# A change to a kernel

A Trainium2 kernel in Tile. Each change is traced through the code before it is run; then its result is given, and at the end why.

## The inputs

From the reference program:

~~~python
D_MODEL = 1024
BATCH = 1
SEQ = 1024
DEPTH = 1
CTX_LEN = 256
GRID_W = 64
N_MIXERS = 3
ALPHA = (2 * DEPTH) ** 0.25
BETA = (8 * DEPTH) ** -0.25
LN_EPS = 1e-6
RMS_EPS = 1e-6
N_MOD = 6
FFN_HIDDEN = -(-8 * D_MODEL // (3 * 256)) * 256
POOL_WINDOWS = (2, 4, 8, 16)
N_POOL_GROUPS = len(POOL_WINDOWS)
POOL_GROUP_DIM = D_MODEL // N_POOL_GROUPS
HGRN_HEAD_DIM = 128
HGRN_HEADS = D_MODEL // HGRN_HEAD_DIM
HGRN_CHUNK = 64
NA_HEAD_DIM = 64
NA_HEADS = D_MODEL // NA_HEAD_DIM
NA_ROWS = 8
NA_COLS = 16
NA_QBLOCK = 16
NA_KBAND = 32
N_POOL_LAYERS = len(range(0, DEPTH, N_MIXERS))
N_HGRN_LAYERS = len(range(1, DEPTH, N_MIXERS))
N_NA_LAYERS = len(range(2, DEPTH, N_MIXERS))
DEPTH_2 = 2
EPS = 1e-6
DA_HEADS = 8
DA_QK_DIM = 64
DA_V_DIM = 2 * DA_QK_DIM
DA_WIDTH = DA_HEADS * DA_V_DIM
Q_BLOCK = 128
ML_HEADS = 4
ML_QK_DIM = 128
ML_V_DIM = 256
ML_WIDTH = ML_HEADS * ML_V_DIM
ML_CHUNK = 128
CONV_WIDTH = 4
SG_GROUPS = 8
SG_CHUNK = 128
SG_WIDTH = 2 * D_MODEL
def setup_inputs(seed=0):
    out = dict(first_inputs(seed))
    for name, value in second_inputs(seed + 1).items():
        if name != "x":
            out[name + "_2"] = value
    return out
def setup_inputs(seed=0):
    import zlib
    import numpy as np
    out = dict(_drawn_inputs(seed))
    spreads = {}
    factors = {'pool_scale': 8.0,
     'l0_b_igate_2': 64.0,
     'l0_conv_b_2': 4.337,
     'l0_lambda_k2_2': 7.049,
     'l1_sg_norm_g_2': 3.525}
    for name, (base, spread) in spreads.items():
        noise = np.random.default_rng([zlib.crc32(name.encode()), seed]).standard_normal(out[name].shape)
        drawn = base * np.exp(spread * noise) if base else spread * noise
        out[name] = __import__('jax').numpy.asarray(drawn.astype(out[name].dtype))
    for name, factor in factors.items():
        out[name] = (out[name] * factor).astype(out[name].dtype)
    return out
~~~

## The kernel

This version passes the check below. Parts that the changes do not touch are left out, as marked.

~~~python
import math
from contextlib import ExitStack
import numpy as np
import concourse.bacc as bacc
import concourse.bass as bass
import concourse.tile as tile
from concourse import mybir
from concourse.bass_utils import run_bass_kernel_spmd
F32 = mybir.dt.float32
F32R = mybir.dt.float32r
BF16 = mybir.dt.bfloat16
AF = mybir.ActivationFunctionType
ALU = mybir.AluOpType
AX = mybir.AxisListType
PSUM = bass.MemoryType.PSUM
DRAM = bass.MemoryType.DRAM
P = 128
S = 1024
D = 1024
KD = D // P
NT = S // P
F = 2816
NF = F // P
ALPHA = 2.0 ** 0.25
EPS = 1e-6
WINDOWS = (2, 4, 8, 16)
PAD = 8
LAM_INIT = 0.8 - 0.6 * math.exp(-0.3 * 0)
ML_SCALE = 4.0 * math.sqrt(128.0)
E_Q, E_K, E_V, E_Z = 0, 1024, 2048, 3072
E_MQ, E_MK, E_MV, E_G, E_MO, E_MZ = 4096, 4608, 5120, 6144, 6152, 7176
C_ID, C_U, C_FAC, C_CNT, NCONST = 0, 128, 256, 288, 352
# ... lines 33 to 45 left out
R_C, R_SC1, R_G1, R_SH2, R_SC2, R_G2, R_LG, R_LB, R_CW, R_CB, R_DG, R_MG, R_SG, NROWS = (
    0, 8, 16, 24, 32, 40, 48, 56, 64, 96, 104, 105, 107, 123)
def visit(j, n):
    if j < n - 2:
        return [(j, t) for t in range(NT)]
    if j < n - 1:
        return []
    return [(g, t) for half in range(2) for g in (n - 2, n - 1) for t in range(4 * half, 4 * half + 4)]
def build(tc, A, out, dbg=None):
# ... lines 55 to 57 left out
    const = es.enter_context(tc.tile_pool(name="const", bufs=1))
    dram = es.enter_context(tc.tile_pool(name="dram", bufs=1, space=DRAM))
    htp = es.enter_context(tc.tile_pool(name="htp", bufs=1))
    wp = es.enter_context(tc.tile_pool(name="wp", bufs=2))
    ps = es.enter_context(tc.tile_pool(name="ps", bufs=2, space=PSUM))
    def dtile(name, shape):
        if name in dbg:
            return dbg[name]
        return dram.tile(shape, F32, name=name, tag=name)
# ... lines 67 to 73 left out
    accp_ = accp.enter_context(tc.tile_pool(name="accp", bufs=1, side="right"))
    acc = [accp_.tile([P, D], F32, name=f"acc{t}", tag=f"acc{t}") for t in range(NT)]
    g2row = accp_.tile([P, D], F32, name="g2row")
    rows = const.tile([P, P], F32, name="rows", tag="dg", bufs=2)
    nc.vector.memset(rows, 0.0)
    nc.gpsimd.dma_start(out=rows[R_C:R_C + 8, :], in_=A["c"].rearrange("o (k p) -> (o k) p", p=P))
    cst = const.tile([P, NCONST], F32, name="cst")
# ... lines 81 to 83 left out
    ident = cst[:, C_ID:C_ID + P]
    upper = cst[:, C_U:C_U + P]
    identb = const.tile([P, P], BF16, name="identb")
    maskb = const.tile([P, P], BF16, name="maskb")
# ... lines 88 to 91 left out
    mhalf = const.tile([P, 8], F32, name="mhalf")
    nc.vector.memset(mhalf, -0.5)
    junk = const.tile([P, S], BF16, name="junk")
    ones = const.tile([P, P], F32, name="ones")
    nc.vector.memset(ones, 1.0)
    def rsqrt(o, v):
        nc.gpsimd.tensor_tensor(out=o, in0=v, in1=mhalf[:v.shape[0], :v.shape[1]], op=ALU.pow)
    class HT:
        def __init__(self, name):
            self.hi = [htp.tile([P, KD, 512], F32R, name=f"{name}_hi{h}", tag=f"hi{h}") for h in range(2)]
            self.lo = [htp.tile([P, KD, 512], F32R, name=f"{name}_lo{h}", tag=f"lo{h}") for h in range(2)]
    def load_w(srcs, scale=None):
        hi = wp.tile([P, KD, 256], F32R, name="whi", tag="whi")
        lo = wp.tile([P, KD, 256], F32R, name="wlo", tag="wlo")
        for kk in range(2):
            raw = wp.tile([P, 4, 256], F32, name="wraw", tag="wraw", bufs=3)
# ... lines 108 to 118 left out
    def load_wo(src, j, scale=None, row=None):
        hi = wp.tile([P, 2, D], F32R, name="wohi", tag="whi")
        lo = wp.tile([P, 2, D], F32R, name="wolo", tag="wlo")
        for b in range(2):
            raw = wp.tile([P, D], F32, name="wraw", tag="wraw", bufs=3)
            nc.sync.dma_start(out=raw, in_=src[(2 * j + b) * P:(2 * j + b + 1) * P, :])
            if row is not None:
                nc.gpsimd.tensor_tensor(out=raw, in0=raw, in1=row, op=ALU.mult)
            if scale is None:
                nc.scalar.activation(out=hi[:, b, :], in_=raw, func=AF.Copy)
                nc.vector.tensor_tensor(out=lo[:, b, :], in0=raw, in1=hi[:, b, :].bitcast(F32), op=ALU.subtract)
            else:
                sc = scale(2 * j + b)
                nc.scalar.activation(out=hi[:, b, :], in_=raw, func=AF.Identity, scale=sc)
                nc.vector.scalar_tensor_tensor(out=lo[:, b, :], in0=raw, scalar=sc, in1=hi[:, b, :].bitcast(F32),
                                               op0=ALU.mult, op1=ALU.subtract)
        return hi, lo
    def t_unit(o, w, c0, ht, half, c=P):
        whi, wlo = w
        for k in range(KD):
            a, b = whi[:, k, c0:c0 + c], wlo[:, k, c0:c0 + c]
            nc.tensor.matmul(o, lhsT=a, rhs=ht.hi[half][:, k, :], start=(k == 0), stop=False)
            nc.tensor.matmul(o, lhsT=a, rhs=ht.lo[half][:, k, :], start=False, stop=False)
            nc.tensor.matmul(o, lhsT=b, rhs=ht.hi[half][:, k, :], start=False, stop=(k == KD - 1))
    def n_unit(o, w, ht, t):
        whi, wlo = w
        h, ts = t // 4, slice((t % 4) * P, (t % 4 + 1) * P)
        for k in range(KD):
            a, b = ht.hi[h][:, k, ts], ht.lo[h][:, k, ts]
            nc.tensor.matmul(o, lhsT=a, rhs=whi[:, k, :], start=(k == 0), stop=False)
            nc.tensor.matmul(o, lhsT=a, rhs=wlo[:, k, :], start=False, stop=False)
            nc.tensor.matmul(o, lhsT=b, rhs=whi[:, k, :], start=False, stop=(k == KD - 1))
    def n_product(w, ht, evac):
        for pr in range(4):
            o = ps.tile([P, 2, 256], F32, name="mm", tag="mm")
            for i in range(2):
                n_unit(o[:, i, :], w, ht, 2 * pr + i)
            evac(pr, o)
    def split_into(ht, t, src, tmp, pool_lo):
        h, ts = t // 4, slice((t % 4) * P, (t % 4 + 1) * P)
        for d in range(2):
            tp = ps.tile([P, 4, P], F32, name="tp", tag="x")
# ... lines 161 to 169 left out
            else:
                nc.scalar.activation(out=hi, in_=tp, func=AF.Copy)
                nc.vector.tensor_tensor(out=lo, in0=tp, in1=hi.bitcast(F32), op=ALU.subtract)
    def bcast(dst, src):
        nc.sync.dma_start(out=dst, in_=src.partition_broadcast(P))
    mw, mb = A["mod_w"][0], A["mod_b"]
    def put_rows(r, src):
        nc.gpsimd.dma_start(out=rows[r:r + src.shape[0], :], in_=src)
    v8 = lambda ap: ap.rearrange("o (k p) -> (o k) p", p=P)
    v1 = lambda ap: ap.rearrange("(k p) -> k p", p=P)
    put_rows(R_SC1, v8(mb[:, D:6 * D]))
    put_rows(R_LG, v8(A["ln_g"][0, 0:1, :]))
    put_rows(R_LB, v8(A["ln_b"][0, 0:1, :]))
# ... lines 183 to 187 left out
    tp = ps.tile([P, 8], F32, name="tp", tag="x")
    nc.tensor.transpose(tp, rows[0:8, :], ident[0:8, 0:8])
    s_c = const.tile([P, KD], F32, name="s_c")
    nc.scalar.activation(out=s_c, in_=tp, func=AF.Silu)
    cols = const.tile([P, P], F32, name="cols")
    tp = ps.tile([P, P], F32, name="tp", tag="x")
    nc.tensor.transpose(tp, rows, ident)
    nc.vector.tensor_copy(cols, tp)
    wog = const.tile([P, 3], F32, name="wog")
    nc.vector.tensor_scalar(out=wog[:, 0:1], in0=cols[:, R_DG:R_DG + 1], scalar1=0.5 * (1.0 - LAM_INIT),
                            scalar2=None, op0=ALU.mult)
    nc.vector.tensor_scalar(out=wog[:, 1:3], in0=cols[:, R_MG:R_MG + 2], scalar1=0.5, scalar2=None, op0=ALU.mult)
    with tc.tile_pool(name="st", bufs=1) as st:
        r4 = wp.tile([P, 2, D], F32, name="r4", tag="whi")
        nc.scalar.dma_start(out=r4[:, 0, :], in_=A["pool_scale"][0:1, :].partition_broadcast(P))
        nmod = [0]
        def mod_piece(ch, j):
            m = htp.tile([P, KD, 512], F32, name="mw", tag=("hi0", "lo0", "hi1", "lo1")[nmod[0] % 4])
            nmod[0] += 1
            for kk in range(2):
                nc.sync.dma_start(out=m[:, 4 * kk:4 * kk + 4, :],
                                  in_=mw[kk * 512:(kk + 1) * 512, ch * D + j * 512:ch * D + (j + 1) * 512]
                                  .rearrange("(k p) c -> p k c", p=P))
            return m
        def mod_cols(ch, bias, name):
            o = ps.tile([P, KD], F32, name="mc", tag="mm")
            for j in range(2):
                m = mod_piece(ch, j)
                for b in range(4):
                    for k in range(KD):
                        nc.tensor.matmul(o[:, 4 * j + b:4 * j + b + 1], lhsT=m[:, k, b * P:(b + 1) * P],
                                         rhs=s_c[:, k:k + 1], start=(k == 0), stop=(k == KD - 1))
            r = const.tile([P, KD], F32, name=name)
            nc.vector.tensor_tensor(out=r, in0=o, in1=bias, op=ALU.add)
            return r
        def row_of(col, dst):
            for j in range(2):
                o = ps.tile([P, 4, P], F32, name="mr", tag="mm")
                for b in range(4):
                    dg = const.tile([P, P], F32, name="dg", tag="dg", bufs=2)
                    nc.vector.tensor_scalar(out=dg, in0=ident, scalar1=col[:, 4 * j + b:4 * j + b + 1], scalar2=None,
                                            op0=ALU.mult)
                    nc.tensor.matmul(o[:, b, :], lhsT=ones, rhs=dg, start=True, stop=True)
                nc.vector.tensor_copy(dst(j), o.rearrange("p b c -> p (b c)"))
        sc1 = mod_cols(1, cols[:, R_SC1:R_SC1 + 8], "sc1")
        sc1p = const.tile([P, KD], F32, name="sc1p")
        nc.vector.tensor_scalar(out=sc1p, in0=sc1, scalar1=1.0, scalar2=None, op0=ALU.add)
        pT = st.tile([P, KD, S + 2 * PAD], F32, name="pT")
        nc.gpsimd.memset(pT[:, :, 0:PAD], 0.0)
        nc.gpsimd.memset(pT[:, :, PAD + S:], 0.0)
        for t in range(NT):
            tp = ps.tile([P, KD, P], F32, name="tp8", tag="s")
            for b in range(KD):
                nc.tensor.transpose(tp[:, b, :], acc[t][:, b * P:(b + 1) * P], ident)
            for i in range(2):
                nc.scalar.activation(out=pT[:, 4 * i:4 * i + 4, PAD + t * P:PAD + (t + 1) * P],
                                     in_=tp[:, 4 * i:4 * i + 4, :], func=AF.Copy)
        for b in (7, 6, 5, 4, 3, 2, 1, 0):
            g = b // 2
            w = WINDOWS[g]
            lo = w // 2
            pool = b in (7, 5)
            eng = nc.gpsimd if pool else nc.vector
            xT = pT[:, b, :]
            cur, n = xT, S + 2 * PAD
            step = 1
            win = (wp if pool else st).tile([P, S + 2 * PAD], F32, name="win", tag="wraw" if pool else "win",
                                            bufs=3 if pool else 1)
            while step < w:
                eng.tensor_tensor(out=win[:, :n - step], in0=cur[:, :n - step], in1=cur[:, step:n], op=ALU.add)
# ... lines 258 to 261 left out
            ed = st.tile([P, 16], F32, name="ed", bufs=2)
# ... lines 263 to 270 left out
        pw = wp.tile([P, KD, 256], F32, name="pw", tag="wlo")
        nc.sync.dma_start(out=pw, in_=A["pool_w"][0].rearrange("g (k p) d -> p (g k) d", p=P))
        for g, w in enumerate(WINDOWS):
            nc.vector.tensor_scalar(out=r4[:, 0, g * 256:(g + 1) * 256], in0=r4[:, 0, g * 256:(g + 1) * 256],
                                    scalar1=1.0 / w, scalar2=None, op0=ALU.mult)
        for b in range(KD):
            g = b // 2
            nc.vector.scalar_tensor_tensor(out=pw[:, b, :], in0=pw[:, b, :], scalar=sc1p[:, b:b + 1],
                                           in1=r4[:, 0, g * 256:(g + 1) * 256], op0=ALU.mult, op1=ALU.mult)
        g1 = mod_cols(2, cols[:, R_G1:R_G1 + 8], "g1")
        row_of(g1, lambda j: r4[:, 1, j * 512:(j + 1) * 512])
        for b in range(KD):
            g = b // 2
            nc.vector.tensor_tensor(out=pw[:, b, :], in0=pw[:, b, :], in1=r4[:, 1, g * 256:(g + 1) * 256],
                                    op=ALU.mult)
        def ln_stats(x, mv):
            bs = const.tile([P, 2, 6], F32, name="bs", bufs=2)
            for i in range(2):
                nc.vector.bn_stats(out=bs[:, i, :], in_=x[:, i * 512:(i + 1) * 512])
            nc.vector.bn_aggr(out=mv, in_=bs)
            nc.vector.tensor_scalar(out=mv[:, 1:2], in0=mv[:, 1:2], scalar1=EPS, scalar2=None, op0=ALU.add)
            rsqrt(mv[:, 1:2], mv[:, 1:2])
        for t in range(NT):
            a = acc[t]
            y = ps.tile([P, D], F32, name="yp", tag="s")
# ... lines 296 to 299 left out
            if t in (0, NT - 1):
                for g in range(4):
                    gs = slice(g * 256, (g + 1) * 256)
                    yf = st.tile([P, 256], F32, name="yf", bufs=2)
                    nc.scalar.activation(out=yf, in_=y[:, gs], func=AF.Identity,
                                         scale=cst[:, C_FAC + g * NT + t:C_FAC + g * NT + t + 1])
                    nc.vector.scalar_tensor_tensor(out=a[:, gs], in0=a[:, gs], scalar=ALPHA, in1=yf,
                                                   op0=ALU.mult, op1=ALU.add)
            else:
                nc.vector.scalar_tensor_tensor(out=a, in0=a, scalar=ALPHA, in1=y, op0=ALU.mult, op1=ALU.add)
            mv = const.tile([P, 2], F32, name="mv", bufs=2)
            ln_stats(a, mv)
            nc.vector.tensor_scalar(out=a, in0=a, scalar1=mv[:, 0:1], scalar2=mv[:, 1:2],
                                    op0=ALU.subtract, op1=ALU.mult)
        sc2 = mod_cols(4, cols[:, R_SC2:R_SC2 + 8], "sc2")
        sh2 = mod_cols(3, cols[:, R_SH2:R_SH2 + 8], "sh2")
        ht = HT("h")
        hG = const.tile([P, KD], F32, name="hG")
        hB = const.tile([P, KD], F32, name="hB")
        nc.vector.tensor_scalar(out=sc2, in0=sc2, scalar1=1.0, scalar2=None, op0=ALU.add)
        nc.vector.tensor_tensor(out=hG, in0=sc2, in1=cols[:, R_LG:R_LG + 8], op=ALU.mult)
        nc.vector.tensor_tensor(out=hB, in0=sc2, in1=cols[:, R_LB:R_LB + 8], op=ALU.mult)
        nc.vector.tensor_tensor(out=hB, in0=hB, in1=sh2, op=ALU.add)
        first = [load_w([A["ffn_w_in"][0][:, 0:256]])]
        for t in range(NT):
            a = acc[t]
            h, ts = t // 4, slice((t % 4) * P, (t % 4 + 1) * P)
            for d in range(2):
                tp = ps.tile([P, 4, P], F32, name="tp", tag="x")
                for k in range(4):
                    nc.tensor.transpose(tp[:, k, :], a[:, (4 * d + k) * P:(4 * d + k + 1) * P], ident)
                hf = st.tile([P, 4, P], F32, name="hf", bufs=2)
                for k in range(4):
                    kk = 4 * d + k
                    if k % 2:
                        nc.scalar.activation(out=hf[:, k, :], in_=tp[:, k, :], func=AF.Identity,
                                             scale=hG[:, kk:kk + 1], bias=hB[:, kk:kk + 1])
                    else:
                        nc.vector.tensor_scalar(out=hf[:, k, :], in0=tp[:, k, :], scalar1=hG[:, kk:kk + 1],
                                                scalar2=hB[:, kk:kk + 1], op0=ALU.mult, op1=ALU.add)
                ksl = slice(4 * d, 4 * d + 4)
                nc.scalar.activation(out=ht.hi[h][:, ksl, ts], in_=hf, func=AF.Copy)
                nc.vector.tensor_tensor(out=ht.lo[h][:, ksl, ts], in0=hf, in1=ht.hi[h][:, ksl, ts].bitcast(F32),
                                        op=ALU.subtract)
        arow = st.tile([P, 2, D], F32, name="arow")
        bcast(arow[:, 0, :], A["ln_g"][0, 0:1, :])
        bcast(arow[:, 1, :], A["ln_b"][0, 0:1, :])
        nc.scalar.mul(arow, arow, ALPHA)
        for a in acc:
            nc.gpsimd.tensor_tensor(out=a, in0=a, in1=arow[:, 0, :], op=ALU.mult)
            nc.gpsimd.tensor_tensor(out=a, in0=a, in1=arow[:, 1, :], op=ALU.add)
    with tc.tile_pool(name="ff", bufs=1, reuse_waits="tile") as ff:
        w_in, w_out = A["ffn_w_in"][0], A["ffn_w_out"][0]
        for tag in ("ph", "pl"):
            ff.tile([P, S], F32R, name="first_" + tag, tag=tag, bufs=4)
        nrow = [ff.tile([P, D], F32, name=f"nrow{i}", tag=f"nrow{i}") for i in range(3)]
        bcast(nrow[0], A["ln_g"][0, 1:2, :])
        bcast(nrow[1], A["ln_b"][0, 1:2, :])
        bcast(nrow[2], A["l0_pre_g_2"].rearrange("(o d) -> o d", o=1))
        NG = NF // 2
        hn_t = HT("hn")
        parts = []
        for j in range(NG):
            wg = first[0] if j == 0 else load_w([w_in[:, j * 256:(j + 1) * 256]])
            wu = load_w([w_in[:, F + j * 256:F + (j + 1) * 256]])
            prod = []
            for b in range(2):
                ph = ff.tile([P, S], F32R, name="ph", tag="ph", bufs=4)
                pl = ff.tile([P, S], F32R, name="pl", tag="pl", bufs=4)
                for half in range(2):
                    hs = slice(half * 512, (half + 1) * 512)
                    og = ps.tile([P, 512], F32, name="mm", tag="mm")
                    t_unit(og, wg, b * P, ht, half)
                    sg = ff.tile([P, 512], F32, name="sg", bufs=2)
                    nc.scalar.activation(out=sg, in_=og, func=AF.Silu)
                    ou = ps.tile([P, 512], F32, name="mm", tag="mm")
                    t_unit(ou, wu, b * P, ht, half)
                    nc.vector.tensor_tensor(out=sg, in0=sg, in1=ou, op=ALU.mult)
                    nc.scalar.activation(out=ph[:, hs], in_=sg, func=AF.Copy)
                    nc.vector.tensor_tensor(out=pl[:, hs], in0=sg, in1=ph[:, hs].bitcast(F32), op=ALU.subtract)
                prod.append((ph, pl))
            if j == 0:
                o = ps.tile([P, KD], F32, name="mc", tag="x")
                for i in range(4):
                    ms = []
                    for kk in range(2):
                        m = wp.tile([P, 4, 256], F32, name="mw2", tag="wraw", bufs=3)
                        nc.sync.dma_start(out=m, in_=mw[kk * 512:(kk + 1) * 512, 5 * D + i * 256:5 * D + (i + 1) * 256]
                                          .rearrange("(k p) c -> p k c", p=P))
                        ms.append(m)
                    for b in range(2):
                        for k in range(KD):
                            nc.tensor.matmul(o[:, 2 * i + b:2 * i + b + 1], lhsT=ms[k // 4][:, k % 4, b * P:(b + 1) * P],
                                             rhs=s_c[:, k:k + 1], start=(k == 0), stop=(k == KD - 1))
                g2 = const.tile([P, KD], F32, name="g2")
                nc.vector.tensor_tensor(out=g2, in0=o, in1=cols[:, R_G2:R_G2 + 8], op=ALU.add)
                row_of(g2, lambda j: g2row[:, j * 512:(j + 1) * 512])
            parts.append(prod)
            order = visit(j, NG)
            wo = {g: load_wo(w_out, g, row=g2row) for g in sorted({g for g, _ in order})}
            for jj, t in order:
                prod_, (whi, wlo) = parts[jj], wo[jj]
                o = ps.tile([P, D], F32, name="op", tag="s")
                ts = slice(t * P, (t + 1) * P)
# ... lines 404 to 416 left out
                mv = const.tile([P, 2], F32, name="mv", bufs=2)
                ln_stats(a, mv)
                nmr = const.tile([P, 1], F32, name="nmr", bufs=2)
                nc.vector.scalar_tensor_tensor(out=nmr, in0=mv[:, 0:1], scalar=-1.0, in1=mv[:, 1:2],
                                               op0=ALU.mult, op1=ALU.mult)
                nc.scalar.activation(out=a, in_=a, func=AF.Identity, scale=mv[:, 1:2], bias=nmr)
                nc.vector.tensor_tensor(out=a, in0=a, in1=nrow[0], op=ALU.mult)
                nc.gpsimd.tensor_tensor(out=a, in0=a, in1=nrow[1], op=ALU.add)
                nc.sync.dma_start(out=x2_d[t * P:(t + 1) * P, :], in_=a)
                hn = ff.tile([P, D], F32, name="hn", tag="hn", bufs=1)
# ... lines 427 to 430 left out
    out_product(tc, locals(), "o0", y0_d, A["l0_w_out_2"],
                lambda blk: wog[:, 0:1] if blk < 8 else wog[:, 1 + blk % 2:2 + blk % 2],
                A["l0_post_g_2"], x2_d, A["l1_pre_g_2"], h1_d, (hh := HT("ho")))
    ht = hh
# ... lines 435 to 437 left out
def pre_norm(nc, const, junk, rsqrt, hn, split_into, ht, t, a, grow, tmp, pool_lo):
    ss = const.tile([P, 1], F32, name="ss", bufs=2)
    nc.scalar.activation(out=junk, in_=a, func=AF.Square, accum_out=ss)
    nc.vector.tensor_scalar(out=ss, in0=ss, scalar1=1.0 / D, scalar2=EPS, op0=ALU.mult, op1=ALU.add)
    rsqrt(ss, ss)
    nc.vector.scalar_tensor_tensor(out=hn, in0=a, scalar=ss, in1=grow, op0=ALU.mult, op1=ALU.mult)
    split_into(ht, t, hn, tmp, pool_lo)
def even_mixer(tc, L):
    nc = tc.nc
    A, ht, ps, const, dram, cols, ident, identb, maskb, upper = (
        L[n] for n in ("A", "ht", "ps", "const", "dram", "cols", "ident", "identb", "maskb", "upper"))
    load_w, t_unit, n_product, rsqrt, bcast, junk, wp = (
        L[n] for n in ("load_w", "t_unit", "n_product", "rsqrt", "bcast", "junk", "wp"))
    y0_d, gt_d, mx_d = L["y0_d"], L["gt_d"], L["mx_d"]
    w_in = A["l0_w_in_2"]
    with tc.tile_pool(name="ev", bufs=1, reuse_waits="tile") as ev:
        for tag, n, w_ in (("f0", 1, S + 4), ("f1", 1, S + 4), ("f4", 1, S), ("f2", 1, S), ("f3", 1, S), ("f5", 1, S),
                           ("pe0", 2, S), ("pe1", 2, S), ("yn", 1, S), ("th", 2, 512)):
            ev.tile([P, w_], F32, name="first_" + tag, tag=tag, bufs=n)
        gw = const.tile([P, KD, 8], F32, name="gw")
        nc.sync.dma_start(out=gw, in_=w_in[:, E_G:E_G + 8].rearrange("(k p) c -> p k c", p=P))
        gwh = const.tile([P, KD, 8], F32R, name="gwh")
        gwl = const.tile([P, KD, 8], F32R, name="gwl")
        nc.vector.tensor_copy(gwh, gw)
        nc.vector.tensor_tensor(out=gwl, in0=gw, in1=gwh.bitcast(F32), op=ALU.subtract)
        gb = const.tile([8, 1], F32, name="gb")
        nc.sync.dma_start(out=gb[0:4, :], in_=A["l0_b_igate_2"].rearrange("(h o) -> h o", o=1))
        nc.sync.dma_start(out=gb[4:8, :], in_=A["l0_b_fgate_2"].rearrange("(h o) -> h o", o=1))
        gtmp = ev.tile([P, 2048], F32, name="gtmp", tag="og")
        gts = gtmp[0:8, 0:S]
        for half in range(2):
            o = ps.tile([P, 512], F32, name="mm", tag="mm")
# ... lines 470 to 473 left out
        R = 32
# ... lines 475 to 484 left out
        tp = ps.tile([P, R], F32, name="tp", tag="x")
# ... lines 486 to 488 left out
        bc = ps.tile([R, P], F32, name="bc", tag="x")
# ... lines 490 to 494 left out
        cm = [ev.tile([R, 64 + P], F32, name=f"cm{i}", tag="C", bufs=2) for i in range(2)]
# ... lines 496 to 503 left out
        rp = ps.tile([P, 64], F32, name="rp", tag="x")
        nc.tensor.matmul(rp[0:1, 0:32], lhsT=bcum[:, P - 1:P], rhs=ident[:R, :R], start=True, stop=True)
        nc.tensor.matmul(rp[0:1, 32:64], lhsT=cmx[:, P - 1:P], rhs=ident[:R, :R], start=True, stop=True)
        rw = const.tile([1, 5, 4, 8], F32, name="rw")
# ... lines 508 to 516 left out
        one = const.tile([1, P], F32, name="one")
        nc.vector.memset(one, 1.0)
        bp = ps.tile([P, 64], F32, name="bp", tag="x")
        nc.tensor.matmul(bp[:, 0:32], lhsT=one, rhs=flat(mp), start=True, stop=True)
        nc.tensor.matmul(bp[:, 32:64], lhsT=one, rhs=flat(tmp), start=True, stop=True)
        mpb = const.tile([P, 32], F32, name="mpb")
        dec = const.tile([P, 32], F32, name="dec")
        nc.vector.tensor_copy(mpb, bp[:, 0:32])
        nc.scalar.activation(out=dec, in_=bp[:, 32:64], func=AF.Exp)
        cp = ps.tile([P, 2], F32, name="cp", tag="x")
        nc.tensor.matmul(cp[0:R, 0:1], lhsT=flat(mp), rhs=one[:, 0:1], start=True, stop=True)
        nc.tensor.matmul(cp[0:R, 1:2], lhsT=flat(mm_), rhs=one[:, 0:1], start=True, stop=True)
        mc = const.tile([R, 2], F32, name="mc2")
# ... lines 530 to 540 left out
        tp = ps.tile([P, 3, R], F32, name="tp", tag="x")
        gcol = const.tile([P, 3, R], F32, name="gcol")
# ... lines 543 to 546 left out
        lv = const.tile([1, 4, 64], F32, name="lv")
        for i, n in enumerate(("q1", "k1", "q2", "k2")):
            nc.sync.dma_start(out=lv[:, i, :], in_=A[f"l0_lambda_{n}_2"].rearrange("(o d) -> o d", o=1))
        lp = const.tile([1, 64], F32, name="lp")
        ls = const.tile([1, 4], F32, name="ls")
# ... lines 552 to 557 left out
        lps = ps.tile([P, 1], F32, name="lps", tag="x")
        nc.tensor.matmul(lps, lhsT=one, rhs=ls[:, 2:3], start=True, stop=True)
        nlam = const.tile([P, 1], F32, name="nlam")
        nc.vector.tensor_copy(nlam, lps)
        def qk_unit(w, c0, half, scale, A_, B_):
            o = ps.tile([P, 512], F32, name="mm", tag="mm")
# ... lines 564 to 574 left out
        def load_qk(h):
            w = load_w([w_in[:, E_Q + h * P:E_Q + (h + 1) * P], w_in[:, E_K + h * P:E_K + (h + 1) * P]])
            qs = [ev.tile([P, S], F32R, name=f"qs{c}", tag=f"f{c}") for c in range(2)]
            ka = [ev.tile([P, S], F32R, name=f"ka{c}", tag=f"f{2 + c}") for c in range(2)]
            kb = [ev.tile([P, S], F32R, name=f"kb{c}", tag=f"f{4 + c}") for c in range(2)]
            for half in range(2):
                qk_unit(w, P, half, 1.0, ka, kb)
                qk_unit(w, 0, half, 0.125, qs, None)
            return qs, ka, kb
        for pair in range(4):
            vn = ev.tile([P, NT, 257], F32, name="vn", tag="vn")
            zs = ev.tile([P, NT, 256], F32, name="zs", tag="zs")
            for hh in range(2):
# ... lines 588 to 591 left out
                    def ev_v(pr, o):
                        nc.scalar.activation(out=vn[:, 2 * pr:2 * pr + 2, 0:256], in_=o, func=AF.Copy)
# ... lines 594 to 596 left out
                if hh == 0:
                    wz = load_w([w_in[:, E_Z + pair * 256:E_Z + (pair + 1) * 256]])
                    def ev_z(pr, o):
                        th = ev.tile([P, 2, 256], F32, name="th", tag="th", bufs=2)
                        nc.scalar.activation(out=th, in_=o, func=AF.Tanh, scale=0.5)
                        nc.vector.scalar_tensor_tensor(out=zs[:, 2 * pr:2 * pr + 2, :], in0=th, scalar=1.0, in1=o,
                                                       op0=ALU.add, op1=ALU.mult)
                    n_product(wz, ht, ev_z)
                s0 = const.tile([P, 2, NT], F32, name="s0", bufs=2)
                yn = ev.tile([P, NT, P], F32, name="yn", tag="yn", bufs=1)
                for ib in range(2):
                    ob = ps.tile([P, 4, P], F32, name="ob", tag="x")
                    for ii in range(4):
                        i = 4 * ib + ii
                        K = (i + 1) * P
                        Kp = (K + 255) // 256 * 256
                        pr_ = []
                        for c in range(2):
                            sp = ps.tile([P, S], F32, name="sp", tag="s")
# ... lines 616 to 622 left out
                            nm = const.tile([P, 1], F32, name="nm", bufs=4)
                            nc.vector.tensor_reduce(out=nm, in_=sp[:, :K], axis=AX.X, op=ALU.max, negate=True)
                            pe = ev.tile([P, S], F32, name=f"pe{c}", tag=f"pe{c}", bufs=2)
# ... lines 626 to 628 left out
                        rr = const.tile([P, 1], F32, name="rr", bufs=4)
# ... lines 630 to 635 left out
                        aT = ev.tile([P, NT, P], F32, name="aT", tag="aT", bufs=2)
                        for j0 in range(0, i + 1, 4):
                            j1 = min(j0 + 4, i + 1)
                            tp = ps.tile([P, 4, P], F32, name="tp", tag="x")
# ... lines 640 to 645 left out
                    fc = const.tile([P, 3, 4], F32, name="fc", bufs=2)
# ... lines 647 to 659 left out
                    tp = ps.tile([P, 4, P], F32, name="tp", tag="x")
                    for ii in range(4):
                        nc.tensor.transpose(tp[:, ii, :], yn[:, 4 * ib + ii, :], ident)
                    yt = ev.tile([P, 512], F32, name="yt", tag="yt", bufs=2)
                    nc.scalar.activation(out=yt, in_=tp, func=AF.Copy)
                    nc.scalar.dma_start(out=y0_d[h * P:(h + 1) * P, ib * 512:(ib + 1) * 512], in_=yt)
        for h in range(4):
            wqk = load_w([w_in[:, E_MQ + h * P:E_MQ + (h + 1) * P], w_in[:, E_MK + h * P:E_MK + (h + 1) * P]])
            qk = []
            for i in range(2):
                blk = i * 4 + h
                xp = ev.tile([P, S + 4], F32, name="xp", tag=f"f{i}")
                nc.vector.memset(xp[:, 0:3], 0.0)
                for half in range(2):
                    o = ps.tile([P, 512], F32, name="mm", tag="mm")
                    t_unit(o, wqk, i * P, ht, half)
                    nc.scalar.activation(out=xp[:, 3 + half * 512:3 + (half + 1) * 512], in_=o, func=AF.Copy)
                cv = ev.tile([P, S], F32, name="cv", tag=f"f{2 + i}")
# ... lines 678 to 683 left out
                th = ev.tile([P, S], F32, name="cth", tag=f"pe{i}", bufs=2)
# ... lines 685 to 688 left out
            mb_ = ev.tile([P, S], F32, name="mb_", tag="f4")
            nc.gpsimd.dma_start(out=mb_, in_=mx_d[h * 8:(h + 1) * 8, :].rearrange("(o c) l -> o (c l)", o=1)
                                .partition_broadcast(P))
            dm = ev.tile([P, NT, P], F32, name="dm", tag="aT", bufs=2)
            iw = ev.tile([P, S], F32, name="iw", tag="f5")
# ... lines 694 to 701 left out
            vn = ev.tile([P, NT, 257], F32, name="vn", tag="vn")
            nc.vector.memset(vn[:, :, 256:257], 1.0)
            wv = load_w([w_in[:, E_MV + h * 256:E_MV + (h + 1) * 256]])
            def ev_v(pr, o):
                nc.scalar.activation(out=vn[:, 2 * pr:2 * pr + 2, 0:256], in_=o, func=AF.Copy)
            n_product(wv, ht, ev_v)
            og = ev.tile([P, NT, 256], F32, name="og", tag="og")
            wo = load_w([w_in[:, E_MO + h * 256:E_MO + (h + 1) * 256]])
            def ev_o(pr, o):
                nc.scalar.activation(out=og[:, 2 * pr:2 * pr + 2, :], in_=o, func=AF.Tanh, scale=0.5)
            n_product(wo, ht, ev_o)
            zs = ev.tile([P, NT, 256], F32, name="zs", tag="zs")
            wz = load_w([w_in[:, E_MZ + h * 256:E_MZ + (h + 1) * 256]])
            def ev_z(pr, o):
                th = ev.tile([P, 2, 256], F32, name="th", tag="th", bufs=2)
                nc.scalar.activation(out=th, in_=o, func=AF.Tanh, scale=0.5)
                nc.vector.scalar_tensor_tensor(out=zs[:, 2 * pr:2 * pr + 2, :], in0=th, scalar=1.0, in1=o,
                                               op0=ALU.add, op1=ALU.mult)
            n_product(wz, ht, ev_z)
            for g4 in range(2):
                sT = ps.tile([P, 4, P], F32, name="sT", tag="x")
# ... lines 723 to 727 left out
            fb = const.tile([P, 4, NT], F32, name="fb", bufs=2)
            den, ss, rc, fa = (fb[:, n, :] for n in range(4))
            C = None
            for c in range(NT):
                hc = h * 8 + c
                cs = slice(c * P, (c + 1) * P)
                o = ps.tile([P, S], F32, name="nu", tag="s")
# ... lines 735 to 737 left out
                if c < NT - 1:
                    tp = ps.tile([P, P], F32, name="tp", tag="x")
                    nc.tensor.transpose(tp, kT[:, cs], ident)
                    kn = ev.tile([P, P], F32, name="kn", tag="kn", bufs=2)
                    nc.scalar.activation(out=kn, in_=tp, func=AF.Identity, scale=wcol[:, hc:hc + 1])
                    nc.tensor.matmul(o[:, 512:769], lhsT=kn, rhs=vn[:, c, :], start=True, stop=True)
                    Cn = ev.tile([P, 257], F32, name="C", tag="C", bufs=2)
# ... lines 745 to 749 left out
                    C = Cn
# ... lines 751 to 765 left out
            for e in range(2):
                for g4 in range(2):
                    tp = ps.tile([P, 4, P], F32, name="tp", tag="x")
                    for i in range(4):
                        nc.tensor.transpose(tp[:, i, :], og[:, 4 * g4 + i, e * P:(e + 1) * P], ident)
                    yt = ev.tile([P, 512], F32, name="yt", tag="yt", bufs=2)
# ... lines 772 to 774 left out
def odd_mixer(tc, L):
    nc = tc.nc
    A, ht, ps, const, cols, ident, upper = (L[n] for n in ("A", "ht", "ps", "const", "cols", "ident", "upper"))
    load_w, t_unit, n_product, rsqrt, bcast, junk, wp = (
        L[n] for n in ("load_w", "t_unit", "n_product", "rsqrt", "bcast", "junk", "wp"))
    y1_d = L["y1_d"]
    w_in = A["l1_w_in_2"]
    with tc.tile_pool(name="od", bufs=1, reuse_waits="tile") as od:
        vn = [od.tile([P, NT, 256], F32, name=f"v{b}", tag=f"v{b}") for b in range(8)]
        sv = const.tile([P, NT, 8], F32, name="sv")
        for b in range(8):
            w = load_w([w_in[:, 2048 + b * 256:2048 + (b + 1) * 256]])
            def ev_v(pr, o):
                dst = vn[b][:, 2 * pr:2 * pr + 2, :]
                nc.scalar.activation(out=dst, in_=o, func=AF.Gelu_apprx_tanh)
                for i in range(2):
                    nc.scalar.activation(out=junk[:, 0:256], in_=dst[:, i, :], func=AF.Square,
                                         accum_out=sv[:, 2 * pr + i, b:b + 1])
            n_product(w, ht, ev_v)
        ws = od.tile([P, 8, P], F32, name="ws")
        nc.sync.dma_start(out=ws, in_=A["l1_w_spatial_2"].rearrange("g t s -> t g s"))
        for g4 in range(2):
            tp = ps.tile([P, 4, P], F32, name="tp", tag="x")
# ... lines 798 to 801 left out
        bb = od.tile([P, 8, P], F32, name="bb")
        nc.gpsimd.dma_start(out=bb.rearrange("p g t -> p (g t)"),
                            in_=A["l1_b_spatial_2"].rearrange("(o g) t -> o (g t)", o=1).partition_broadcast(P))
        rv = const.tile([P, NT], F32, name="rv")
# ... lines 806 to 811 left out
        for e2 in range(8):
            wu = load_w([w_in[:, e2 * 256:(e2 + 1) * 256]])
            wz = load_w([w_in[:, 4096 + e2 * 256:4096 + (e2 + 1) * 256]])
            for b in range(2):
                e = 2 * e2 + b
                for half in range(2):
                    o = ps.tile([P, 512], F32, name="mm", tag="mm")
                    t_unit(o, wu, b * P, ht, half)
                    u = od.tile([P, 512], F32, name="u", bufs=2)
                    nc.scalar.activation(out=u, in_=o, func=AF.Gelu_apprx_tanh)
                    o = ps.tile([P, 512], F32, name="mm", tag="mm")
                    t_unit(o, wz, b * P, ht, half)
                    th = od.tile([P, 512], F32, name="th", bufs=2)
# ... lines 825 to 827 left out
                    o = ps.tile([P, 4, P], F32, name="vs", tag="x")
# ... lines 829 to 831 left out
                    y = od.tile([P, 512], F32, name="y", bufs=2)
# ... lines 833 to 838 left out
def out_product(tc, L, name, y_d, w_out, wscale, post_g, res_d, pre_g, dst, ht):
    nc = tc.nc
    ps, const, load_wo, rsqrt, bcast, junk, split_into = (
        L[n] for n in ("ps", "const", "load_wo", "rsqrt", "bcast", "junk", "split_into"))
    row = lambda v: v.rearrange("(o d) -> o d", o=1)
    with tc.tile_pool(name=name, bufs=1, reuse_waits="tile") as op:
        op.tile([P, S], F32, name="first_yr", tag="yr", bufs=2)
        pg = op.tile([P, D], F32, name="pg")
        if pre_g is not None:
            ng = op.tile([P, D], F32, name="ng")
        for tag in ("yh", "yl"):
            op.tile([P, S], F32R, name="first_" + tag, tag=tag, bufs=4)
        acc = [op.tile([P, D], F32, name=f"{name}a{t}", tag=f"a{t}") for t in range(NT)]
# ... lines 852 to 854 left out
        NG = 8
        parts = []
        for j in range(NG):
            yb = []
            for b in range(2):
                raw = op.tile([P, S], F32, name="yr", tag="yr", bufs=2)
                r0 = (2 * j + b) * P
                nc.sync.dma_start(out=raw, in_=y_d[r0:r0 + P, :])
                yh = op.tile([P, S], F32R, name="yh", tag="yh", bufs=4)
                yl = op.tile([P, S], F32R, name="yl", tag="yl", bufs=4)
# ... lines 865 to 868 left out
            for jj, t in visit(j, NG):
                yb_, whi, wlo = parts[jj]
                ts = slice(t * P, (t + 1) * P)
                o = ps.tile([P, D], F32, name="op", tag="s")
# ... lines 873 to 888 left out
                res = op.tile([P, D], F32, name="res", tag="res", bufs=2)
                nc.sync.dma_start(out=res, in_=res_d[ts, :])
                ss = const.tile([P, 1], F32, name="ss", bufs=2)
# ... lines 892 to 899 left out
_INS = ["x", "c", "mod_w", "mod_b", "ln_g", "ln_b", "ffn_w_in", "ffn_w_out", "pool_w", "pool_scale",
# ... lines 901 to 904 left out
def kernel(**inputs):
    nc = bacc.Bacc("TRN2", target_bir_lowering=False, num_devices=1)
    arrays, aps = {}, {}
    for name in _INS:
        a = np.ascontiguousarray(inputs[name])
        arrays[f"in_{name}"] = a
        aps[name] = nc.dram_tensor(f"in_{name}", a.shape, mybir.dt.from_np(a.dtype), kind="ExternalInput").ap()
    cst = shape_constants()
    arrays["in_cst"] = cst
    aps["cst"] = nc.dram_tensor("in_cst", cst.shape, F32, kind="ExternalInput").ap()
    out = nc.dram_tensor("out", (1, S, D), F32, kind="ExternalOutput").ap()
# ... lines 916 to 920 left out
~~~

## The check

Each version is built for the chip and then run in the instruction-level simulator with its race detector on. The run must end, and the outputs must be finite and agree with the reference within bounds. A version can fail by a data race, a semaphore race, a deadlock, NaN or inf, wrong values, a read of memory that it has not written, or a refusal by the build. The simulator fills memory that was never written with NaN and refuses most reads of bytes that still belong to an earlier tile. Tile gives a tile its slot at its first write; tiles of one tag take their slots in the order in which the code first writes them, while other ready work may be reordered; a deadlock over slots is found when the kernel is built. The race detector takes semaphore waits and drains, with what follows from them, as order. Queue order serves between TensorE's matmuls and transposes, except in the row-tile case below; on another engine it does not order a compute instruction's write after an earlier compute instruction's read, whatever the distance. It also counts as data races, when nothing orders them, two engines on one PSUM bank and 32-partition quadrant, reads included; two matmuls from different row tiles of one tiling mode into one bank and quadrant; and two Pool instructions in which different Q7 cores both read or both write the same 16 partitions, the cores being counted from each operand's start partition. A wait on an engine's compute instruction covers its earlier compute instructions. Most reads of SBUF or PSUM bytes last written under another tensor's name are refused, padding included.

## Change 1, to the kernel above

~~~diff
--- before.py
+++ after.py
@@ -200,6 +200,7 @@
     with tc.tile_pool(name="st", bufs=1) as st:
         r4 = wp.tile([P, 2, D], F32, name="r4", tag="whi")
         nc.scalar.dma_start(out=r4[:, 0, :], in_=A["pool_scale"][0:1, :].partition_broadcast(P))
+        nc.scalar.dma_start(out=r4[:, 1, :], in_=mb[0:1, 2 * D:3 * D].partition_broadcast(P))
         nmod = [0]
         def mod_piece(ch, j):
             m = htp.tile([P, KD, 512], F32, name="mw", tag=("hi0", "lo0", "hi1", "lo1")[nmod[0] % 4])
@@ -209,26 +210,32 @@
                                   in_=mw[kk * 512:(kk + 1) * 512, ch * D + j * 512:ch * D + (j + 1) * 512]
                                   .rearrange("(k p) c -> p k c", p=P))
             return m
-        def mod_cols(ch, bias, name):
-            o = ps.tile([P, KD], F32, name="mc", tag="mm")
+        def weighted_sum(pool, tag, parts):
+            f = pool.tile([P, 512], F32, name="wsum", tag=tag, bufs=2)
+            n = parts[0].shape[1]
+            nc.vector.tensor_scalar(out=f[:, :n], in0=parts[0], scalar1=s_c[:, 0:1], scalar2=None, op0=ALU.mult)
+            for k in range(1, KD):
+                nc.vector.scalar_tensor_tensor(out=f[:, :n], in0=parts[k], scalar=s_c[:, k:k + 1], in1=f[:, :n],
+                                               op0=ALU.mult, op1=ALU.add)
+            return f
+        def mod_rows(ch, use):
             for j in range(2):
                 m = mod_piece(ch, j)
-                for b in range(4):
-                    for k in range(KD):
-                        nc.tensor.matmul(o[:, 4 * j + b:4 * j + b + 1], lhsT=m[:, k, b * P:(b + 1) * P],
-                                         rhs=s_c[:, k:k + 1], start=(k == 0), stop=(k == KD - 1))
+                o = ps.tile([P, 512], F32, name="mr", tag="mm")
+                for k in range(KD):
+                    nc.tensor.matmul(o, lhsT=s_c[:, k:k + 1].to_broadcast([P, P]), rhs=m[:, k, :],
+                                     start=(k == 0), stop=(k == KD - 1))
+                use(j, o)
+        def mod_cols(ch, bias, name):
             r = const.tile([P, KD], F32, name=name)
-            nc.vector.tensor_tensor(out=r, in0=o, in1=bias, op=ALU.add)
+            def use(j, o):
+                dg = st.tile([P, 4, P], F32, name="dg4", tag="hf", bufs=2)
+                nc.vector.tensor_tensor(out=dg, in0=o.rearrange("p (b c) -> p b c", b=4),
+                                        in1=ident[:, None, :].to_broadcast([P, 4, P]), op=ALU.mult)
+                nc.vector.tensor_reduce(out=r[:, 4 * j:4 * j + 4], in_=dg, axis=AX.X, op=ALU.add)
+            mod_rows(ch, use)
+            nc.vector.tensor_tensor(out=r, in0=r, in1=bias, op=ALU.add)
             return r
-        def row_of(col, dst):
-            for j in range(2):
-                o = ps.tile([P, 4, P], F32, name="mr", tag="mm")
-                for b in range(4):
-                    dg = const.tile([P, P], F32, name="dg", tag="dg", bufs=2)
-                    nc.vector.tensor_scalar(out=dg, in0=ident, scalar1=col[:, 4 * j + b:4 * j + b + 1], scalar2=None,
-                                            op0=ALU.mult)
-                    nc.tensor.matmul(o[:, b, :], lhsT=ones, rhs=dg, start=True, stop=True)
-                nc.vector.tensor_copy(dst(j), o.rearrange("p b c -> p (b c)"))
         sc1 = mod_cols(1, cols[:, R_SC1:R_SC1 + 8], "sc1")
         sc1p = const.tile([P, KD], F32, name="sc1p")
         nc.vector.tensor_scalar(out=sc1p, in0=sc1, scalar1=1.0, scalar2=None, op0=ALU.add)
@@ -277,8 +284,10 @@
             g = b // 2
             nc.vector.scalar_tensor_tensor(out=pw[:, b, :], in0=pw[:, b, :], scalar=sc1p[:, b:b + 1],
                                            in1=r4[:, 0, g * 256:(g + 1) * 256], op0=ALU.mult, op1=ALU.mult)
-        g1 = mod_cols(2, cols[:, R_G1:R_G1 + 8], "g1")
-        row_of(g1, lambda j: r4[:, 1, j * 512:(j + 1) * 512])
+        def use_g1(j, o):
+            g1 = r4[:, 1, j * 512:(j + 1) * 512]
+            nc.vector.tensor_tensor(out=g1, in0=o, in1=g1, op=ALU.add)
+        mod_rows(2, use_g1)
         for b in range(KD):
             g = b // 2
             nc.vector.tensor_tensor(out=pw[:, b, :], in0=pw[:, b, :], in1=r4[:, 1, g * 256:(g + 1) * 256],
@@ -300,7 +309,7 @@
             if t in (0, NT - 1):
                 for g in range(4):
                     gs = slice(g * 256, (g + 1) * 256)
-                    yf = st.tile([P, 256], F32, name="yf", bufs=2)
+                    yf = st.tile([P, 512], F32, name="yf", tag="hf", bufs=2)[:, 0:256]
                     nc.scalar.activation(out=yf, in_=y[:, gs], func=AF.Identity,
                                          scale=cst[:, C_FAC + g * NT + t:C_FAC + g * NT + t + 1])
                     nc.vector.scalar_tensor_tensor(out=a[:, gs], in0=a[:, gs], scalar=ALPHA, in1=yf,
@@ -312,7 +321,15 @@
             nc.vector.tensor_scalar(out=a, in0=a, scalar1=mv[:, 0:1], scalar2=mv[:, 1:2],
                                     op0=ALU.subtract, op1=ALU.mult)
         sc2 = mod_cols(4, cols[:, R_SC2:R_SC2 + 8], "sc2")
-        sh2 = mod_cols(3, cols[:, R_SH2:R_SH2 + 8], "sh2")
+        sh2 = const.tile([P, KD], F32, name="sh2")
+        o = ps.tile([P, KD], F32, name="mc", tag="mm")
+        for j in range(2):
+            m = mod_piece(3, j)
+            f = weighted_sum(st, "hf", [m[:, k, :] for k in range(KD)])
+            for b in range(4):
+                nc.tensor.matmul(o[:, 4 * j + b:4 * j + b + 1], lhsT=f[:, b * P:(b + 1) * P], rhs=ones[:, 0:1],
+                                 start=True, stop=True)
+        nc.vector.tensor_tensor(out=sh2, in0=o, in1=cols[:, R_SH2:R_SH2 + 8], op=ALU.add)
         ht = HT("h")
         hG = const.tile([P, KD], F32, name="hG")
         hB = const.tile([P, KD], F32, name="hB")
@@ -328,10 +345,10 @@
                 tp = ps.tile([P, 4, P], F32, name="tp", tag="x")
                 for k in range(4):
                     nc.tensor.transpose(tp[:, k, :], a[:, (4 * d + k) * P:(4 * d + k + 1) * P], ident)
-                hf = st.tile([P, 4, P], F32, name="hf", bufs=2)
+                hf = st.tile([P, 4, P], F32, name="hf", tag="hf", bufs=2)
                 for k in range(4):
                     kk = 4 * d + k
-                    if k % 2:
+                    if k == 3:
                         nc.scalar.activation(out=hf[:, k, :], in_=tp[:, k, :], func=AF.Identity,
                                              scale=hG[:, kk:kk + 1], bias=hB[:, kk:kk + 1])
                     else:
@@ -370,7 +387,7 @@
                     hs = slice(half * 512, (half + 1) * 512)
                     og = ps.tile([P, 512], F32, name="mm", tag="mm")
                     t_unit(og, wg, b * P, ht, half)
-                    sg = ff.tile([P, 512], F32, name="sg", bufs=2)
+                    sg = ff.tile([P, 512], F32, name="sg", tag="sg", bufs=2)
                     nc.scalar.activation(out=sg, in_=og, func=AF.Silu)
                     ou = ps.tile([P, 512], F32, name="mm", tag="mm")
                     t_unit(ou, wu, b * P, ht, half)
@@ -379,7 +396,7 @@
                     nc.vector.tensor_tensor(out=pl[:, hs], in0=sg, in1=ph[:, hs].bitcast(F32), op=ALU.subtract)
                 prod.append((ph, pl))
             if j == 0:
-                o = ps.tile([P, KD], F32, name="mc", tag="x")
+                bcast(g2row, mb[0:1, 5 * D:6 * D])
                 for i in range(4):
                     ms = []
                     for kk in range(2):
@@ -387,13 +404,11 @@
                         nc.sync.dma_start(out=m, in_=mw[kk * 512:(kk + 1) * 512, 5 * D + i * 256:5 * D + (i + 1) * 256]
                                           .rearrange("(k p) c -> p k c", p=P))
                         ms.append(m)
-                    for b in range(2):
-                        for k in range(KD):
-                            nc.tensor.matmul(o[:, 2 * i + b:2 * i + b + 1], lhsT=ms[k // 4][:, k % 4, b * P:(b + 1) * P],
-                                             rhs=s_c[:, k:k + 1], start=(k == 0), stop=(k == KD - 1))
-                g2 = const.tile([P, KD], F32, name="g2")
-                nc.vector.tensor_tensor(out=g2, in0=o, in1=cols[:, R_G2:R_G2 + 8], op=ALU.add)
-                row_of(g2, lambda j: g2row[:, j * 512:(j + 1) * 512])
+                    f = weighted_sum(ff, "sg", [ms[k // 4][:, k % 4, :] for k in range(KD)])
+                    o = ps.tile([P, 256], F32, name="mr", tag="mm")
+                    nc.tensor.matmul(o, lhsT=ones, rhs=f[:, 0:256], start=True, stop=True)
+                    gs = g2row[:, i * 256:(i + 1) * 256]
+                    nc.vector.tensor_tensor(out=gs, in0=o, in1=gs, op=ALU.add)
             parts.append(prod)
             order = visit(j, NG)
             wo = {g: load_wo(w_out, g, row=g2row) for g in sorted({g for g, _ in order})}
~~~

### Trace

1. The diff, hunk by hunk.
   - r4: a second scalar-queue DMA fills `r4[:, 1, :]` with columns 2D:3D of `mb`.
   - Helpers: `mod_cols` is rewritten over a new `mod_rows`, `weighted_sum` is added and `row_of` is removed. Tags touched: PSUM "mm", `st` "hf", `htp` hi0/lo0/hi1/lo1.
   - g1: `use_g1` adds the PSUM row to `r4[:, 1, :]` in place. The const tile g1 goes.
   - yf: moves to tag "hf", declared [P,512] and sliced to 256.
   - sh2: built from `weighted_sum` and one-column matmuls into a "mm" tile.
   - hf: gets an explicit tag, and k of 0, 1, 2 go to VectorE, 3 to ScalarE.
   - sg: gets an explicit tag.
   - g2 block: `bcast` of `mb` into g2row, then four 256-wide pieces through `weighted_sum(ff, "sg", ...)`, a ones matmul, and an add in place.

2. r4. `mb[0:1, 2 * D:3 * D]` has the same two dimensions that `v8(mb[:, D:6 * D])` uses. That call puts chunk 1 at row 8, chunk 2 at 16, chunk 3 at 24, chunk 4 at 32 and chunk 5 at 40. These are R_SC1, R_G1, R_SH2, R_SC2 and R_G2, so chunk 2 is g1's bias. Both halves of r4, 1024 floats each, are written by DMA before any read. The destination form equals the one for half 0.

3. `mod_rows`. The stationary operand is `s_c[:, k:k+1].to_broadcast([P, P])`: 128 partitions through dim 0, then step 0 over 128 columns. The moving operand is `m[:, k, :]`, 512 fp32. The output is `[P, 512]` fp32, 2 KiB.
   - Does it fit one bank? The Trainium skill's PSUM page allows 512 output columns per matmul, exactly this width.
   - Is a zero step legal for the stationary operand? Every dim after the first is an ordinary element step per the SBUF page; the partition dim steps one row. K is 128 and M is 128. Fast weight load is not used with fp32, and its step range would include 0 anyway.
   - Value: out[i, n] = sum over k, p of s_c[p,k] * m[p,k,n], the same for each i. start is true at k=0, stop at k=7, one group in the bank at a time. This is the modulation row repeated in each partition.

4. `mod_cols`. At j=0, `dg` takes `o` seen as (b c) with b=4, times `ident[:, None, :]` broadcast to [P,4,P]. One input is PSUM, the other SBUF, legal on VectorE. dg[p,b,c] is o[p, 128b+c] where c equals p, else 0. The reduce over X writes r[p,b] = row[128b+p] into `r[:, 0:4]`; j=1 writes `r[:, 4:8]`. All eight columns are written before `r + bias`. The old result was column 4j+b with partition = c, the same layout. All is fp32, so no low-precision accumulation arises.

5. g1 and pw. At j=0 `g1 = r4[:, 1, 0:512]`, `out=g1, in0=o, in1=g1`: row plus bias row, elementwise in place with identical addresses. j=1 does 512:1024. The later `pw` multiply reads all of `r4[:, 1, :]`. The value equals the former `row_of(g1)`.

6. Tags in `htp`. nmod runs 0..7: chunk 1 takes hi0, lo0; chunk 2 hi1, lo1; chunk 4 hi0, lo0; chunk 3 hi1, lo1. That is the previous order. `HT("h")` then reuses all four, each after its last matmul or VectorE read; Tile makes these waits from the recorded accessors.

7. Tag "hf" in `st`, two slots of 2048 bytes. First-write order: dg4 twice (sc1), yf four times at t=0, four at t=7, dg4 twice (sc2), wsum twice, hf sixteen times.
   - Can the slots lock? sc2's dg4 waits on yf of t=7, which needs y, pw, g1. g1 needs "mm" tiles 3 and 4 in code order; sc2's are 5 and 6, sh2's is 7. sh2's tile waits for an sc2 tile to be read by dg4, which waits for yf. Nothing in y (tag "s") needs "mm" tile 5 or later. The chain runs one way only.
   - The slot consumers are all finite: reduce, scalar_tensor_tensor, PE, copy and subtract. No hf tile is held while a later one is required; wsum 0 is read by four matmuls and freed.
   - Unwritten bytes? yf writes 0:256 and reads 0:256 only. dg4, wsum (n = 512) and hf write all 512 columns before any whole read.

8. sh2. f[p,c] = sum over k of m[p,k,c]*s_c[p,k], k=0 by `tensor_scalar`, k=1..7 in place. The scalar columns are fp32 [P,1]. The matmul with lhsT = f[:, 128b:128b+128] and rhs = ones[:, 0:1] gives sum over p of f[p, 128b+c] at partition c, column 4j+b. Eight matmuls with start=True share a bank: does a later start damage an earlier column? The PSUM page says bits are cleared, not data, and each column has one matmul only. Columns 0..7 are all written before the add reads them. `mod_piece(3, j)` and R_SH2 match.

9. The hf split. k = 0, 1, 2 by `tensor_scalar` mult then add, k = 3 by Identity with scale and bias. All four quarters are written and the formula is the same. tp is read by two engines in one bank, as PSUM collisions would forbid if unordered; the Trainium skill's bank rule is met because Tile serializes same-bank accesses within a tensor.

10. g2. At j=0 in `ff`: ms holds two wraw tiles of three slots. i=0 takes A, B; i=1 takes C and then waits for A, which frees after VectorE reads it at k=3. The last trip, i=3, takes its tiles the same way. The wo loads come later in code order.
   - f: n is 256, so `f[:, :256]` is written and `f[:, 0:256]` is read by the matmul. The remaining half is never read under that name; the next sg is written whole by Silu.
   - Slots of "sg", 2: the four sg of j=0 precede the four wsum. Each sg is freed by ScalarE's copy and VectorE's subtract, neither needing a wsum. ph and pl have four slots and j=0 uses two of each, so no wait there.
   - "mm": og/ou, then four mr tiles, each freed by its add. mr i needs f, f needs ms, ms needs DMA; no later mm tile is needed.
   - Value: ones.T @ f gives the column sums on every partition, 256 wide, added to `g2row[:, 256i:256i+256]`. i = 0..3 covers 1024. `bcast` wrote all of g2row first, from chunk 5. load_wo reads it afterwards on GpSimd, from SBUF.

11. Names and space. The printed lines call `row_of`, g1 and g2 nowhere else. `locals()` still offers every name the mixers take. `ones` and `rows` remain, and the const tag "dg" now holds `rows` only. `st` loses yf's own 2 KiB; const loses g1 and g2; nothing grows. kernel, load_w, split_into and the mixers are partly left out, but no changed name reaches them in printed lines.

12. Weighing. No fault was found. The riskiest new accesses are the zero-step stationary operand in `mod_rows`, whose shape is closed by `to_broadcast([P, P])` with partitions in dim 0, and the shared "hf" slots, closed by the one-way chain through `mod_rows(2, use_g1)`. A residual chance lies with a builder refusal of the zero-step operand. The forecast is that it passes.

Verdict before the run: it passes the check (chance of passing: 88 in 100).

### Result

The version passed the check.

## Why change 1 passed

A near version was refused by the build:

~~~text
ValueError: Not enough space for pool "st" with 52.6875 kb per partition, max_allocated=0 in MemoryType.SB. There was 52.28125 kb per partition left
  Pool allocated at kernel.py:200
  line 932, in kernel: build(tc, aps, out[0])
  line 452, in build: es.close()
~~~

From that version to this one:

~~~diff
--- before.py
+++ after.py
@@ -310,5 +310,5 @@
                 for g in range(4):
                     gs = slice(g * 256, (g + 1) * 256)
-                    yf = st.tile([P, 512], F32, name="yf", tag="yf", bufs=2)[:, 0:256]
+                    yf = st.tile([P, 512], F32, name="yf", tag="hf", bufs=2)[:, 0:256]
                     nc.scalar.activation(out=yf, in_=y[:, gs], func=AF.Identity,
                                          scale=cst[:, C_FAC + g * NT + t:C_FAC + g * NT + t + 1])
@@ -326,5 +326,5 @@
         for j in range(2):
             m = mod_piece(3, j)
-            f = weighted_sum(st, "yf", [m[:, k, :] for k in range(KD)])
+            f = weighted_sum(st, "hf", [m[:, k, :] for k in range(KD)])
             for b in range(4):
                 nc.tensor.matmul(o[:, 4 * j + b:4 * j + b + 1], lhsT=f[:, b * P:(b + 1) * P], rhs=ones[:, 0:1],
~~~

The place that decides is the space for pool "st". Its printed tiles, per partition: `pT` 8 × 1040 × 4 = 33280 bytes, `win` 4160, two `ed` 128, two "hf" slots 4096, `arow` 8192. That is 49856 bytes, 48.6875 KiB.

The near version put `yf` and the sh2 `weighted_sum` under a tag "yf" of their own. Two slots of 512 floats add 4096 bytes, giving 52.6875 KiB, exactly the figure in the message, against 52.28125 left: over by 0.40625 KiB. With `tag="hf"` in both lines the third set of slots is gone and 3.59375 KiB stay free. The kernel before the change had `yf` at 256 floats, 2 KiB in two slots, so it asked for 50.6875 KiB.

The deciding rule is from Tile: tiles of one tag share its `bufs` slots, sized to the largest. The message gives the limit.

Sharing is safe because uses follow one way: dg4 of sc1, `yf`, dg4 of sc2, `wsum`, then `hf`. `mod_rows(2, use_g1)` finishes before y needs it, and each tile is read before a later one needs its slot. Every column read was written under its own name.

The trace in hindsight. The forecast was right. Step 7 decided the slot sharing and step 11 the space: "`st` loses yf's own 2 KiB" recounts as 2 × 256 × 4 = 2048 bytes, and "hf" was already two slots of 2048 bytes. Step 11 did not add up the pool, so it did not show how narrow the margin is: 3.59375 KiB. The pass settles for the builder and simulator the doubt of step 12, the zero-step `to_broadcast([P, P])` stationary operand, whose legality step 3 only inferred from the SBUF page. A chip run of it is not run. Lines left out in load_w and split_into were not relied on.

To carry over. When a change adds or enlarges a tile in a nearly full SBUF pool, add up the pool's tags as bufs times the largest tile. If a tile joins an existing tag to save space, check that the slots' uses run one way and that each tile is written before it is read.
